# A change to a kernel

A Trainium2 kernel in raw Bass for eight cores. Each change is traced through the code before it is run; then its result is given, and at the end why.

## The inputs

From the reference program:

~~~python
D_MODEL = 1024
BATCH = 1
SEQ = 512
DEPTH = 1
MEM_LEN = 256
EPS = 1e-6
M_HEADS = 4
M_INNER = 2 * D_MODEL
M_HD = M_INNER // M_HEADS
M_CONV = 4
M_CHUNK = 128
A_HEADS = 8
A_QK = D_MODEL // 16
A_V = 2 * A_QK
A_WIDTH = A_HEADS * A_V
Q_BLOCK = 128
X_HEADS = 4
X_HD = D_MODEL // X_HEADS
X_WIDTH = X_HEADS * X_HD
REL_BUCKETS = 32
REL_MAX_DIST = 128
D_FF = 2816
N_BRANCH = 3
IN_SIZES = [M_INNER, M_INNER, M_HEADS, M_HEADS,
            A_HEADS * 2 * A_QK, A_HEADS * 2 * A_QK, A_WIDTH,
            X_WIDTH, N_BRANCH * D_MODEL]
IN_WIDTH = sum(IN_SIZES)
IN_SPLITS = [int(s) for s in np.cumsum(IN_SIZES)[:-1]]
kernel_name = 'hybrid_mlstm_diffattn_xattn_block'
~~~

The reference program's inputs, by name, type and shape, before any split over the cores:

~~~text
x: float32 [1, 512, 1024]
mem: float32 [1, 256, 1024]
positions: int32 [512]
rel_bias: float32 [32, 8]
ffn1_norm: float32 [1, 1024]
ffn1_w_gu: float32 [1, 1024, 5632]
ffn1_w_down: float32 [1, 2816, 1024]
mix_norm: float32 [1, 1024]
mem_norm: float32 [1, 1024]
w_in: float32 [1, 1024, 11272]
b_if: float32 [1, 8]
b_gate: float32 [1, 3072]
m_conv_w: float32 [1, 4, 2048]
m_conv_b: float32 [1, 2048]
m_wq: float32 [1, 4, 512, 512]
m_wk: float32 [1, 4, 512, 512]
m_wv: float32 [1, 4, 512, 512]
m_head_norm: float32 [1, 2048]
a_lam_q1: float32 [1, 64]
a_lam_k1: float32 [1, 64]
a_lam_q2: float32 [1, 64]
a_lam_k2: float32 [1, 64]
a_head_norm: float32 [1, 1024]
w_mem_kv: float32 [1, 1024, 2048]
w_branch_m: float32 [1, 2048, 1024]
w_branch_a: float32 [1, 1024, 1024]
w_branch_x: float32 [1, 1024, 1024]
w_out: float32 [1, 1024, 1024]
ffn2_norm: float32 [1, 1024]
ffn2_w_gu: float32 [1, 1024, 5632]
ffn2_w_down: float32 [1, 2816, 1024]
final_norm: float32 [1024]
~~~

## The kernel

This version passes the check below. Parts that the changes do not touch are left out, as marked.

~~~python
from contextlib import ExitStack
import numpy as np
import concourse.bass as bass
from concourse import mybir
F32 = mybir.dt.float32
F32R = mybir.dt.float32r
BF16 = mybir.dt.bfloat16
I32 = mybir.dt.int32
ALU = mybir.AluOpType
ACT = mybir.ActivationFunctionType
AX = mybir.AxisListType
CORES = 8
P = 128
S = 512
Q = S // CORES
OWN = slice(S - Q, S)
D = 1024
KD = D // P
NT = S // P
F = 2816
KF = F // P
COLS = 256
EPS = 1e-6
KB = 1024
MEM = 256
MT = MEM // P
M_HEADS = 4
M_INNER = 2 * D
M_HD = M_INNER // M_HEADS
MK = M_HD // P
XM = M_HEADS * MK
A_HEADS = 8
A_QK = 64
X_HEADS = 4
X_HD = D // X_HEADS
BUCKETS = 32
LAM_INIT = 0.2
M_SCALE = M_HD ** -0.5
A_SCALE = A_QK ** -0.5
X_SCALE = X_HD ** -0.5
HIDE = -1e30
KEYS4 = S // 4
QSTEP = 16
BSTEPS = Q // QSTEP
HALF = D // 2
C_XM, C_O, C_IF = 0, M_INNER, 2 * M_INNER
C_QA = C_IF + 2 * M_HEADS
C_KA, C_VA, C_QX, C_G = C_QA + D, C_QA + 2 * D, C_QA + 3 * D, C_QA + 4 * D
F_ROW = 32
GU = F // COLS
PARTS = ((0, 4), (4, 8), (8, GU))
LAST = len(PARTS) - 1
AHEAD = 2
HI_SLOTS, HI_LATER = 3, 2
def fill_blocks(h):
    if h + 1 < M_HEADS:
        return ("xm", 2 * (h + 1)), ("xm", 2 * (h + 1) + 1)
    return (("va", 0), ("va", 1)) if h + 1 == M_HEADS else (("va", 2), ("va", 3))
def next_fill(h):
    return fill_blocks(h + 1)[0] if h + 1 < M_HEADS else ("va", 2)
def fill_shape(name):
    return name, ("w_xm" if name[0] == "xm" else "w_va"), name[1], KD, COLS, True
def side_blocks(h):
    if h < 3:
        return [(("g", h, c), "w_g", 4 * h + c, 2, D, False) for c in range(4)]
    return [(("qa", c), "w_qa", c, 2, D, False) for c in range(4)]
def weight_blocks():
    order = []
    def split(name, tensor, index, kts=KD, cols=COLS):
        order.append((name, tensor, index, kts, cols, True))
    def plain(name, tensor, index, kts, cols):
        order.append((name, tensor, index, kts, cols, False))
    split(("gate1", 0), "gu1", 0)
# ... lines 74 to 120 left out
BLOCKS = weight_blocks()
NUMBER = {b[0]: n for n, b in enumerate(BLOCKS)}
SPLIT = [n for n, b in enumerate(BLOCKS) if b[5]]
SPLIT_NO = {n: i for i, n in enumerate(SPLIT)}
HALVED = [b[0] for b in BLOCKS if b[0][0] in ("down1", "xm", "va", "ka")]
HALF_NO = {name: i for i, name in enumerate(HALVED)}
def hi_slots():
    held = [-1] * HI_SLOTS
    out = []
    for i, n in enumerate(SPLIT):
        later = i - SPLIT_NO[NUMBER[("if", 0)]] - 1
        slot = i % HI_SLOTS if later < 0 else later % HI_LATER
        out.append((slot, held[slot]))
        held[slot] = n
    return out
HI = hi_slots()
SLOTS = ([(144 + 8 * i, None) for i in range(4)] + [(136, ("up1", 3)), (192, ("if", 0))]
         + [(120, ("xm", 2)), (128, ("xm", 2)), (88, ("ka", 0)), (96, ("ka", 0))]
         + [(16 + 8 * i, ("ka", 3)) for i in range(4)] + [(176 + 8 * i, ("ka", 3)) for i in range(2)]
         + [(80, ("bx", 2)), (64, ("ba", 0)), (48, ("ba", 0)), (56, ("ba", 0)), (72, ("ba", 0))])
def ring():
    held = [-1 if gate is None else NUMBER[gate] for _, gate in SLOTS]
    loads = [0] * len(SLOTS)
    out = []
    for n in range(len(BLOCKS)):
        slot = min((s for s in range(len(SLOTS)) if held[s] < n), key=lambda s: held[s])
        loads[slot] += 1
        out.append((slot, loads[slot], held[slot]))
        held[slot] = n
    return out
RING = ring()
TURNS = ["qx"]
for _h in range(M_HEADS):
    TURNS += [f"q{_h}"] + ([f"y{_h - 1}"] if _h else []) + [f"k{_h}"]
TURNS += [f"y{M_HEADS - 1}", "qa"]
TURN = {n: i for i, n in enumerate(TURNS)}
ROWS = [n for n in TURNS if n[0] != "y"]
ROW = {n: i for i, n in enumerate(ROWS)}
PAR = {}
_col = 0
for _name, _n in (("ffn1_norm", 8), ("mix_norm", 8), ("mem_norm", 8), ("ffn2_norm", 8),
                  ("m_head_norm", 16), ("a_head_norm", 8), ("m_conv_b", 16), ("m_conv_w", 64)):
    PAR[_name] = (_col, _n)
    _col += _n
PAR_COLS = _col
C_IDENT, C_FOLD, C_MASK = 0, P, 2 * P
CONST_COLS = 2 * P + Q
def build(nc, t):
    with ExitStack() as ctx:
        build_in(nc, t, ctx)
def build_in(nc, t, ctx):
    def sem(name):
        return ctx.enter_context(nc.semaphore(name))
    base = -(-nc.sbuf_base // 64) * 64
    def at(name, kb, shape, dtype=F32):
        return nc.alloc_sbuf_tensor_at(name, shape, dtype, offset=base + int(kb * KB))
    xT = at("xT", 0, [P, KD, S])
    h_hl = at("h_hl", 16, [P, 2, KD, S], F32R)
    act_hl = at("act_hl", 48, [P, 2, 8, S], F32R)
    mem_hl = at("mem_hl", 80, [P, 2, KD, MEM], F32R)
# ... lines 181 to 193 left out
    eps_c = at("eps_c", 116.75, [P, 1])
    tokc = at("tokc", 116.8125, [P, NT, M_HEADS])
    lam4 = at("lam4", 118.625, [A_QK, 4])
    bif = at("bif", 118.6875, [M_HEADS, 2])
# ... lines 198 to 237 left out
    xm_tok = at("xm_tok", 80.125, [P, NT, M_HD])
# ... lines 239 to 241 left out
    s_w = at("s_w", 102, [P, NT, Q])
    pv_f = at("pv_f", 103, [P, MK, Q])
# ... lines 244 to 271 left out
    bias_dram = nc.dram_tensor("bias_dram", [A_HEADS * 4, Q, KEYS4], F32, kind="Internal").ap()
    pair = [ctx.enter_context(nc.psum_tensor(f"pair{i}", [P, 2, S], F32)) for i in range(4)]
    def bank(b):
        return pair[b // 2][:, b % 2, :]
    def turned(b, tiles=MK):
        return bank(b)[:, 0:tiles * Q].rearrange("p (k q) -> p k q", q=Q)
    def pcol(name, k=0, n=1):
        return par[:, PAR[name][0] + k:PAR[name][0] + k + n]
    def half_rows(half):
        return slice(half * Q, (half + 1) * Q)
    def quarter(n):
        return slice(n * COLS, (n + 1) * COLS)
# ... lines 284 to 288 left out
    chain_d, chain_a = sem("chain_d"), sem("chain_a")
# ... lines 290 to 304 left out
    tok_made, y_tok_made, tok_turned, fm_made = sem("tok_made"), sem("y_tok_made"), sem("tok_turned"), sem("fm_made")
# ... lines 306 to 308 left out
    pv_ready, pv_made, den_made = sem("pv_ready"), sem("pv_made"), sem("den_made")
# ... lines 310 to 323 left out
    block = ctx.enter_context(nc.Block())
    def done(engine, name):
        engine.wait_ge(block_done, NUMBER[name] + 1)
    def tile_done(engine, name, j):
        if j == 0:
            engine.wait_ge(half_done, HALF_NO[name] + 1)
        else:
            done(engine, name)
# ... lines 332 to 335 left out
        for n, (name, tensor, index, kts, cols, _) in enumerate(BLOCKS):
# ... lines 337 to 343 left out
        for half in range(2):
# ... lines 345 to 348 left out
    def _(pool):
# ... lines 350 to 366 left out
        for half in range(2):
            pool.dma_start(g_sig[half_rows(half), :, :].rearrange("q b c -> q (b c)"),
                           t["b_gate"][half:half + 1, :].to_broadcast([Q, 3 * HALF])).then_inc(bg_loaded, 16)
        pool.memset(qa_bd[:, :, :], 0.0).then_inc(zeros_made, 1)
        pool.wait_ge(pv_ready, M_HEADS)
        for e in range(A_HEADS):
            if e >= 4:
# ... lines 374 to 379 left out
        for half in range(2):
# ... lines 381 to 385 left out
    def _(act):
        a = nc.scalar
        chain = [0]
        def link(ins):
            chain[0] += 1
            ins.then_inc(chain_a, 1)
            act.wait_ge(chain_a, chain[0])
        def hi(n):
            kts, cols = BLOCKS[n][3:5]
            slot, loads, _ = RING[n]
            i = SPLIT_NO[n]
            act.wait_ge(raw_loaded[slot], 16 * loads)
            hi_slot, before = HI[i]
            if before >= 0:
                act.wait_ge(block_done, before + 1)
            a.activation(w_hi[hi_slot][:, 0:kts * cols], w_raw[slot][:, 0:kts * cols], ACT.Copy)\
                .then_inc(hi_made, 1)
        def ahead(name):
            hi(SPLIT[SPLIT_NO[NUMBER[name]] + AHEAD])
        def hi_of(name):
            hi(NUMBER[name])
        def ln_table():
            link(a.activation(smalls[:, 49:50], eps_c[:, 0:1], ACT.Ln))
        def rsqrt_mean(ready, count, out, ln, src, n, made):
            ln_table()
            act.wait_ge(ready, count)
            link(a.activation(ln, src, ACT.Ln, bias=eps_c[:, 0:1], scale=1.0 / n))
            a.activation(out, ln, ACT.Exp, scale=-0.5).then_inc(made, 1)
# ... lines 414 to 422 left out
        for k in range(KD):
            act.wait_ge(h_f_made, k + 1)
            a.activation(h_hl[:, 0, k, :], act_f[:, k % 2, :], ACT.Copy).then_inc(h_hi_made, 1)
        hi(1)
        def bias_step(i):
            act.wait_ge(bias_summed, i + 1)
            if i:
                act.wait_ge(bias_stored, 64 * i)
            a.activation(bias_out[:, :], bank(7), ACT.Identity, bias=rb_base).then_inc(bias_made, 1)
        def mem_kv(c):
            done(act, ("mem", c))
            src = bank(c % 2).rearrange("p (j n) -> p j n", j=2)
            if c < 4:
                dst = k_x[:, 2 * c:2 * c + 2, :]
            else:
                dst = v_x[:, :, (c - 4) * COLS:(c - 3) * COLS]
            a.activation(dst, src, ACT.Copy).then_inc(mem_kv_made, 1)
        def gate_act(i):
            done(act, ("gate1", i))
            if i:
                act.wait_ge(act_made, i)
            a.activation(gate_s[:, :, :], pair[0][:, :, :], ACT.Silu).then_inc(gate_made, 1)
# ... lines 445 to 485 left out
        for c in range(3, 8):
            if c < 7:
                ahead(("mem", c))
            if c < 5:
                for k in range(4 * (c - 3), 4 * (c - 3) + 4):
                    act.wait_ge(h_f_made, KD + k + 1)
                    a.activation(h_hl[:, 0, k, :], act_f[:, k % 2, :], ACT.Copy).then_inc(h_hi_made, 1)
            mem_kv(c)
        def rows(name, src):
            i = ROW[name]
            if i >= 2:
                act.wait_ge(tok_turned, TURN[ROWS[i - 2]] + 1)
            a.activation(tok[i % 2][:, 0:src.shape[1]], src, ACT.Copy).then_inc(tok_made, 1)
        def tap3(x):
            h, e = divmod(x, MK)
            act.wait_ge(xm_made, x + 1)
            a.activation(xc[h % 2][:, e, :], xm_f[h % 2][:, e, 3:3 + S], ACT.Identity, bias=pcol("m_conv_b", x),
                         scale=pcol("m_conv_w", 16 * 3 + x)).then_inc(tap_made, 1)
        def silu(x):
            h, e = divmod(x, MK)
            act.wait_ge(conv_made, x + 1)
            a.activation(xc[h % 2][:, e, :], xc[h % 2][:, e, :], ACT.Silu).then_inc(silu_made, 1)
        def va_copy(c, j):
            tile_done(act, ("va", c), j)
            a.activation(va[:, 2 * j:2 * j + 2, c * COLS:(c + 1) * COLS],
                         bank(j).rearrange("p (s n) -> p s n", s=2), ACT.Copy).then_inc(va_made, 1)
        def token_major(h, st):
            act.wait_ge(xt_turned, NT * h + st + 1)
            a.activation(xm_tok[:, st, :], bank(2), ACT.Copy).then_inc(xt_made, 1)
        done(act, ("if", 0))
        a.activation(g_i[:, :], bank(4)[0:M_HEADS, :], ACT.Identity, bias=bif[:, 0:1])
# ... lines 517 to 520 left out
        a.activation(g_a[:, :], g_a[:, :], ACT.Ln, bias=ones[0:M_HEADS, 0:1]).then_inc(g_pre, 1)
        hi_of(("xm", 0))
        act.wait_ge(lam_summed, 1)
        a.activation(smalls[:, 2:4], bank(6)[:, 0:2], ACT.Exp).then_inc(lam_exp, 1)
        done(act, ("qx", 3))
        rows("qx", bank(3))
        hi_of(("xm", 1))
        act.wait_ge(g_rows_made, 1)
        a.activation(g_own[:, 1:3, :], g_own[:, 1:3, :], ACT.Exp).then_inc(g_em_made, 1)
# ... lines 530 to 538 left out
        tap3(2)
        hi_of(("xm", 2))
        act.wait_ge(x_turned, 1)
        a.activation(x_T[:, :, :, :].rearrange("p a b c -> p (a b c)"), bank(3), ACT.Copy).then_inc(x_T_made, 1)
# ... lines 543 to 547 left out
        def head_sq(h):
            done(act, ("wv", h))
            act.wait_ge(den_made, h + 1)
            a.activation(junk[:, :], bank(3)[:, 0:COLS], ACT.Square, scale=smalls[:, 36:37],
                         accum_out=smalls[:, 40:41]).then_inc(y_sq_made, 1)
        def head_rms(h):
            act.wait_ge(y_folded, h + 1)
            link(a.activation(smalls[:, 41:42], bank(7)[:, 386:387], ACT.Ln, bias=eps_c[:, 0:1], scale=1.0 / M_HD))
            a.activation(smalls[:, 42:43], smalls[:, 41:42], ACT.Exp, scale=-0.5).then_inc(rms_made, 1)
        for h in range(M_HEADS):
            f0, f1 = fill_blocks(h)
            more = h + 1 < M_HEADS
            x0 = MK * (h + 1)
            def after_tile(f, j):
                if more:
                    tap3(x0 + 2 * f + j)
                else:
                    va_copy(f, j)
            after_tile(0, 0)
            if h:
                head_sq(h - 1)
            if more:
                silu(x0)
            after_tile(0, 1)
            if h:
                head_rms(h - 1)
            done(act, ("wq", h))
            rows(f"q{h}", bank(5)[:, 0:COLS])
            if more:
                silu(x0 + 1)
            done(act, ("o", h, 1))
            if h:
                act.wait_ge(y_tok_made, h)
            a.activation(o_f[:, :], bank(4)[:, 0:COLS], ACT.Sigmoid).then_inc(o_made, 1)
            token_major(h, 0)
            done(act, ("wk", h))
            rows(f"k{h}", bank(5)[:, 0:COLS])
            token_major(h, 1)
            hi_of(f1)
            token_major(h, 2)
            if h < 3:
                act.wait_ge(g_added, h + 1)
                a.activation(g_sig[:, h, :], g_sig[:, h, :], ACT.Sigmoid).then_inc(g_sig_made, 1)
            else:
                done(act, ("qa", 3))
                rows("qa", bank(4))
            hi_of(next_fill(h))
            after_tile(1, 0)
            token_major(h, 3)
            if more:
                silu(x0 + 2)
            after_tile(1, 1)
            if more:
                silu(x0 + 3)
        def ka_copy(e):
            tile_done(act, ("ka", e // 2), e % 2)
            if e >= 4:
                act.wait_ge(a_scored, e - 3)
            a.activation(ka[e % 4][:, :], bank(0), ACT.Copy).then_inc(ka_made, 1)
        def exps(e):
            act.wait_ge(a_shifted, e + 1)
            a.activation(probs[e % 2][:, :], probs[e % 2][:, :], ACT.Exp, bias=smalls[:, 8 + e % 2:9 + e % 2],
                         scale=A_SCALE, accum_out=smalls[:, 10 + e % 2:11 + e % 2]).then_inc(a_exp, 1)
        def a_copy(e):
            act.wait_ge(a_turned, e + 1)
            a.activation(a_T[e % 2][:, :, :], turned(6 + e % 2), ACT.Copy).then_inc(a_T_made, 1)
        def a_square(n):
            act.wait_ge(a_out, 4 * n + 4)
            a.activation(o_sq[:, 4 * n:4 * n + 4, :].rearrange("p h q -> p (h q)"), bank(2 - 2 * n)[:, 0:COLS], ACT.Square)\
                .then_inc(a_sq_made, 1)
        def a_rms(n):
            flat = o_sq[:, 4 * n:4 * n + 4, :].rearrange("p h q -> p (h q)")
            act.wait_ge(a_summed, n + 1)
            link(a.activation(flat, bank(4 + 2 * n)[:, 0:COLS], ACT.Ln, bias=eps_c[:, 0:1], scale=1.0 / P))
            a.activation(flat, flat, ACT.Exp, scale=-0.5).then_inc(a_r_made, 1)
        hi_of(("va", 3))
        va_copy(2, 0)
        head_sq(M_HEADS - 1)
        va_copy(2, 1)
        head_rms(M_HEADS - 1)
        hi_of(("ka", 0))
        va_copy(3, 0)
        va_copy(3, 1)
        hi_of(("ka", 1))
        ka_copy(0)
        ka_copy(1)
        hi_of(("ka", 2))
        exps(0)
        exps(1)
        ka_copy(2)
        a_copy(0)
# ... lines 639 to 661 left out
        def mg_copy(n):
            act.wait_ge(mg_turned, n + 1)
            a.activation(mg[:, 4 * n:4 * n + 4, :], turned(6 + n), ACT.Copy).then_inc(mg_made, 1)
        def rms(first, out, made):
            for n in range(2):
                act.wait_ge(x2_made, first + n + 1)
                a.activation(m_t[:, quarter(n)], xo[:, quarter(n)], ACT.Square,
                             accum_out=smalls[:, 43 + n:44 + n]).then_inc(x2_sq_made, 1)
            ln_table()
            act.wait_ge(x2_folded, first // 2 + 1)
            link(a.activation(smalls[:, 45:46], bank(7)[:, 386:387], ACT.Ln, bias=eps_c[:, 0:1], scale=1.0 / D))
            a.activation(out, smalls[:, 45:46], ACT.Exp, scale=-0.5).then_inc(made, 1)
# ... lines 674 to 677 left out
        def act2_copy(i):
            act.wait_ge(act2_turned, i + 1)
            a.activation(act2_T[:, 2 * i:2 * i + 2, :], turned(2 + i % 2, 2), ACT.Copy).then_inc(act2_ready, 1)
# ... lines 681 to 691 left out
    def _(dve):
        v = nc.vector
        chain = [0]
        def link(ins):
            chain[0] += 1
            ins.then_inc(chain_d, 1)
            dve.wait_ge(chain_d, chain[0])
        def lo(n):
            kts, cols = BLOCKS[n][3:5]
            slot, i = RING[n][0], SPLIT_NO[n]
            dve.wait_ge(hi_made, i + 1)
            w = slice(0, kts * cols)
            v.tensor_tensor(w_lo[slot][:, w], w_raw[slot][:, w], w_hi[HI[i][0]][:, w].bitcast(F32), ALU.subtract)\
                .then_inc(lo_made, 1)
        def ahead(name):
            lo(SPLIT[SPLIT_NO[NUMBER[name]] + AHEAD])
        def lo_of(name):
            lo(NUMBER[name])
        def cols_bc(cols, tiles):
            return cols.unsqueeze(2).to_broadcast([P, tiles, Q])
# ... lines 712 to 746 left out
        def bias_step(i):
            if i >= 2:
                dve.wait_ge(bias_summed, i - 1)
            v.tensor_tensor(past[i % 2][:, :, :],
                            pq_s[:, i * QSTEP:(i + 1) * QSTEP].unsqueeze(2).to_broadcast([P, QSTEP, KEYS4]),
                            pk_s[:, :].unsqueeze(1).to_broadcast([P, QSTEP, KEYS4]), ALU.is_ge).then_inc(past_made, 1)
        def norm_all(gain, ready, k0, k1, base):
            def h_f(k):
                if k - k0 >= 2:
                    dve.wait_ge(ready, base + k - 1)
                elif k == k0 and base + k0:
                    dve.wait_ge(*((ready, base + k0) if k0 else (act_ready, GU)))
                v.scalar_tensor_tensor(out=act_f[:, k % 2, :], in0=xT[:, k, :], scalar=pcol(gain, k), in1=rinv[:, :],
                                       op0=ALU.mult, op1=ALU.mult).then_inc(h_f_made, 1)
# ... lines 761 to 823 left out
        def xm_copy(x):
            h, e = divmod(x, MK)
            tile_done(dve, ("xm", x // 2), x % 2)
            v.tensor_tensor(xm_f[h % 2][:, e, 3:3 + S], bank(x % 2), valid[:, :], ALU.mult).then_inc(xm_made, 1)
        def taps(x):
            h, e = divmod(x, MK)
            dve.wait_ge(tap_made, x + 1)
            for tap in range(3):
                ins = v.scalar_tensor_tensor(out=xc[h % 2][:, e, :], in0=xm_f[h % 2][:, e, tap:tap + S],
                                             scalar=pcol("m_conv_w", 16 * tap + x), in1=xc[h % 2][:, e, :],
                                             op0=ALU.mult, op1=ALU.add)
                if tap < 2:
                    link(ins)
            ins.then_inc(conv_made, 1)
        def turned_copy(name, dst, b=7, tiles=MK):
            dve.wait_ge(tok_turned, TURN[name] + 1)
            v.tensor_copy(dst, turned(b, tiles)).then_inc(fm_made, 1)
        link(v.memset(one_row[:, :], 1.0))
        link(v.tensor_scalar(g_pen[:, :], valid[0:M_HEADS, :], -1.0, -HIDE, ALU.add, ALU.mult))
# ... lines 843 to 850 left out
        link(v.tensor_tensor_scan(g_m[:, :], g_i[:, :], g_i[:, :], 0.0, ALU.max, ALU.max))
        link(v.tensor_scalar(g_own[:, 0, :], g_m[:, OWN], -1.0, None, ALU.mult))
        v.tensor_tensor(g_own[:, 1, :], g_own[:, 0, :], g_b[:, OWN], ALU.subtract)
        v.tensor_tensor(g_own[:, 2, :], g_own[:, 0, :], g_b[:, OWN], ALU.subtract).then_inc(g_rows_made, 1)
        lo_of(("xm", 0))
        lo_of(("xm", 1))
        xm_copy(0)
        turned_copy("qx", q_x[:, :, :], tiles=KD)
        taps(0)
        xm_copy(1)
        dve.wait_ge(x_scored, 1)
        link(v.tensor_reduce(smalls[:, 16:18], bank(3).rearrange("p (a m) -> p a m", a=2), AX.X, ALU.max))
        v.tensor_scalar(smalls[:, 18:20], smalls[:, 16:18], -X_SCALE, None, ALU.mult).then_inc(x_max, 1)
        taps(1)
        dve.wait_ge(x_exp, 1)
        link(v.reciprocal(smalls[:, 22:24], smalls[:, 20:22]))
        for p in range(2):
            ins = v.tensor_scalar(x_mix[:, p, :], ident, smalls[:, 22 + p:23 + p], None, ALU.mult)
        ins.then_inc(x_mixed, 1)
        dve.wait_ge(g_turned, 1)
        link(v.tensor_copy(tokc[:, :, :].rearrange("p s h -> p (s h)"), bank(7)[:, 0:NT * M_HEADS]))
        xm_copy(2)
        lo_of(("xm", 2))
        taps(2)
        dve.wait_ge(g_spread, 1)
        v.tensor_copy(em_c[:, :], bank(5)[:, 0:M_HEADS])
        for h in range(M_HEADS):
            for st in range(NT):
                src, c = bank(6)[:, h * Q:(h + 1) * Q], tokc[:, st, h:h + 1]
                if st < NT - 1:
                    ins = v.tensor_scalar(wT[:, h, st, :], src, c, None, ALU.add)
                else:
                    ins = v.scalar_tensor_tensor(out=wT[:, h, st, :], in0=src, scalar=c, in1=mask, op0=ALU.add,
                                                 op1=ALU.add)
        ins.then_inc(w_arg, 1)
        xm_copy(3)
        taps(3)
        link(v.memset(xm_f[1][:, :, 0:3], 0.0))
        dve.wait_ge(x_out, 1)
        v.tensor_copy(yx[:, :, :], turned(3, KD)).then_inc(yx_made, 1)
        link(v.tensor_tensor(smalls[:, 6:7], smalls[:, 3:4], smalls[:, 2:3], ALU.subtract))
        link(v.tensor_scalar(lamc[Q:P, :], smalls[Q:P, 6:7], -LAM_INIT, None, ALU.add))
        v.tensor_scalar(par[:, PAR_COLS:PAR_COLS + A_HEADS], pcol("a_head_norm", 0, A_HEADS), 1.0 - LAM_INIT, None,
                        ALU.mult)
        def pv_copy(h):
            dve.wait_ge(pv_ready, h + 1)
            v.tensor_copy(pv_f[:, :, :], bank(6)[:, COLS:].rearrange("p (s q) -> p s q", q=Q)).then_inc(pv_made, 1)
            den, d = bank(7)[:, 384:385], smalls[:, 38:39]
            link(v.scalar_tensor_tensor(out=d, in0=den, scalar=-1.0, in1=em_c[:, h:h + 1], op0=ALU.mult, op1=ALU.max))
            link(v.tensor_tensor(d, den, d, ALU.max))
            v.reciprocal(smalls[:, 36:37], d).then_inc(den_made, 1)
        def y_tok(h):
            dve.wait_ge(o_made, h + 1)
            dve.wait_ge(rms_made, h + 1)
            rr = smalls[:, 37:38]
            link(v.tensor_tensor(rr, smalls[:, 36:37], smalls[:, 42:43], ALU.mult))
            v.scalar_tensor_tensor(out=y_t[:, :], in0=bank(3)[:, 0:COLS], scalar=rr, in1=o_f[:, :], op0=ALU.mult,
                                   op1=ALU.mult).then_inc(y_tok_made, 1)
        def y_m(h):
            dve.wait_ge(tok_turned, TURN[f"y{h}"] + 1)
            v.tensor_tensor(ym[:, MK * h:MK * (h + 1), :], turned(7), cols_bc(pcol("m_head_norm", MK * h, MK), MK),
                            ALU.mult).then_inc(fm_made, 1)
        for h in range(M_HEADS):
            f0, f1 = fill_blocks(h)
            more = h + 1 < M_HEADS
            x0 = MK * (h + 1)
            if h:
                pv_copy(h - 1)
# ... lines 919 to 924 left out
            if more:
                taps(x0 + 1)
            turned_copy(f"q{h}", q_f[:, :, :])
            if h:
                y_m(h - 1)
            turned_copy(f"k{h}", qk_f[:, :, :])
            lo_of(f1)
            if h < 3:
                if h == 0:
                    dve.wait_ge(bg_loaded, 32)
                done(dve, ("g", h, 3))
                v.tensor_tensor(g_sig[:, h, :], bank(4), g_sig[:, h, :], ALU.add).then_inc(g_added, 1)
            lo_of(next_fill(h))
# ... lines 938 to 941 left out
            if h == 0:
                dve.wait_ge(w_made, 1)
            v.scalar_tensor_tensor(out=s_w[:, :, :], in0=turned(6), scalar=M_SCALE, in1=wT[:, h, :, :], op0=ALU.mult,
                                   op1=ALU.mult).then_inc(sw_made, 1)
            if more:
                xm_copy(x0 + 3)
                taps(x0 + 3)
        def shift(e):
            dve.wait_ge(a_scored, e + 1)
            dve.wait_ge(bias_loaded[e % 4], 32 * (e // 4 + 1))
            if e >= 2:
                dve.wait_ge(a_turned, e - 1)
            top = smalls[:, 12 + e % 2:13 + e % 2]
            link(v.tensor_tensor_reduce(probs[e % 2][:, :], bank(4 + e % 2), bias_sb[e % 4][:, :], 1.0, HIDE * 10,
                                        ALU.add, ALU.max, top))
            v.tensor_scalar(smalls[:, 8 + e % 2:9 + e % 2], top, -A_SCALE, None, ALU.mult).then_inc(a_shifted, 1)
        def mix(e):
            dve.wait_ge(a_exp, e + 1)
            r = smalls[:, 14 + e % 2:15 + e % 2]
            link(v.reciprocal(r, smalls[:, 10 + e % 2:11 + e % 2]))
            link(v.tensor_tensor(r, r, lamc[:, :], ALU.mult))
            v.tensor_scalar(a_mix[e % 2][:, :], stack, r, None, ALU.mult).then_inc(a_mixed, 1)
        def a_norm(n):
            r = slice(4 * n, 4 * n + 4)
            dve.wait_ge(a_r_made, n + 1)
            link(v.tensor_tensor(ya[:, r, :], turned(2 - 2 * n), o_sq[:, r, :], ALU.mult))
            v.tensor_tensor(ya[:, r, :], ya[:, r, :], cols_bc(par[:, PAR_COLS + 4 * n:PAR_COLS + 4 * n + 4], 4),
                            ALU.mult).then_inc(ya_made, 1)
# ... lines 970 to 974 left out
        dve.wait_ge(zeros_made, 1)
        dve.wait_ge(tok_turned, TURN["qa"] + 1)
        for half in range(2):
            r = half_rows(half)
            ins = v.tensor_copy(qa_bd[r, :, r], turned(7, A_HEADS)[r])
        ins.then_inc(fm_made, 1)
        lo_of(("ka", 1))
        for e in range(0, 2):
# ... lines 983 to 1023 left out
        for i in range(GU):
# ... lines 1025 to 1027 left out
            v.scalar_tensor_tensor(out=act2[i % 2][:, :], in0=bank(i % 2)[:, P:2 * P], scalar=smalls[:, 46:47],
                                   in1=gs2[i % 2][:, :], op0=ALU.mult, op1=ALU.mult).then_inc(act2_made, 1)
        done(dve, ("down2", GU - 1))
        dve.wait_ge(x2_made, 2)
        for n in range(2):
# ... lines 1033 to 1041 left out
    def _(pe):
        mm = nc.tensor.matmul
        def take(name):
            n = NUMBER[name]
            kts, cols = BLOCKS[n][3:5]
            slot, i = RING[n][0], SPLIT_NO[n]
            pe.wait_ge(lo_made, i + 1)
            return (w_hi[HI[i][0]][:, 0:kts * cols].rearrange("p (k c) -> p k c", c=cols),
                    w_lo[slot][:, 0:kts * cols].rearrange("p (k c) -> p k c", c=cols))
        def product(out, wh, wl, xh, xl, first, last):
            mm(out, wh, xh, start=first, stop=False)
            mm(out, wh, xl, start=False, stop=False)
            return mm(out, wl, xh, start=False, stop=last)
        def own(name, out, x, k0=0, first=True, last=True):
            n = NUMBER[name]
            kts, cols = BLOCKS[n][3:5]
            slot, loads, _ = RING[n]
            pe.wait_ge(raw_loaded[slot], 16 * loads)
            w = w_raw[slot][:, 0:kts * cols].rearrange("p (k h c) -> p k h c", k=kts, h=2)
            for k in range(kts):
                for half in range(2):
                    ins = mm(out[half_rows(half), :], x(k0 + k), w[:, k, half, :], start=first and k == 0,
                             stop=last and k == kts - 1, tile_position=(0, half * Q))
            ins.then_inc(block_done, 1)
        def h_tile(k):
            return h_own[:, k, :]
        def turn(name):
            n = TURN[name]
            if name[0] == "y":
                pe.wait_ge(y_tok_made, int(name[1]) + 1)
                src = y_t
            else:
                pe.wait_ge(tok_made, ROW[name] + 1)
                src = tok[ROW[name] % 2]
            if n:
                pe.wait_ge(fm_made, n)
            for j in range(4 if name in ("qx", "qa") else 2):
                ins = nc.tensor.transpose(bank(7)[:, j * P:(j + 1) * P], src[:, j * P:(j + 1) * P], ident)
            ins.then_inc(tok_turned, 1)
        def all_tokens(name, outs, x_hl, ready=None):
            wh, wl = take(name)
            kts = BLOCKS[NUMBER[name]][3]
            for k in range(kts):
                if ready:
                    pe.wait_ge(ready[0], ready[1] + k + 1)
                for j, out in enumerate(outs):
                    c = slice(j * P, (j + 1) * P)
                    ins = product(out, wh[:, k, c], wl[:, k, c], x_hl[:, 0, k, :], x_hl[:, 1, k, :], k == 0,
                                  k == kts - 1)
            ins.then_inc(block_done, 1)
        def tile_of(name, j, out, x_hl):
            wh, wl = take(name)
            kts = BLOCKS[NUMBER[name]][3]
            c = slice(j * P, (j + 1) * P)
            for k in range(kts):
                ins = product(out, wh[:, k, c], wl[:, k, c], x_hl[:, 0, k, :], x_hl[:, 1, k, :], k == 0, k == kts - 1)
            ins.then_inc(block_done if j else half_done, 1)
        def mem_block(c):
            if c < 2:
                pe.wait_ge(gate_made, GU)
            else:
                pe.wait_ge(mem_kv_made, c - 1)
            if c == 0:
                pe.wait_ge(mem_ready, KD)
            wh, wl = take(("mem", c))
            out = bank(c % 2).rearrange("p (j n) -> p j n", j=2)
            for j in range(2):
                r = slice(j * P, (j + 1) * P)
                for k in range(KD):
                    first, last = k == 0, k == KD - 1
                    xh, xl = mem_hl[:, 0, k, :], mem_hl[:, 1, k, :]
                    if c < 4:
                        ins = product(out[:, j, :], wh[:, k, r], wl[:, k, r], xh, xl, first, last)
                    else:
                        ins = product(out[:, j, :], xh[:, r], xl[:, r], wh[:, k, :], wl[:, k, :], first, last)
            ins.then_inc(block_done, 1)
        pe.wait_ge(consts_made, 3)
        for k in range(KD):
            if k % 2 == 0:
                pe.wait_ge(sq_made, k // 2 + 1)
            ins = mm(bank(4), ones[:, :], sq[:, k, :], start=k == 0, stop=k == KD - 1)
        ins.then_inc(sum_ready, 1)
        pe.wait_ge(pos_made, 1)
        mm(bank(6), sign_row[:, :], pos_r[:, :], start=True, stop=True).then_inc(pos_spread, 1)
        def bias_step(i):
            pe.wait_ge(past_made, i + 1)
            if i:
                pe.wait_ge(bias_made, i)
            for j in range(4):
                for part in range(3):
                    ins = mm(bank(7)[j * 32:(j + 1) * 32, :], step_b[part][:, :],
                             past[i % 2][:, 4 * j:4 * j + 4, :].rearrange("p q c -> p (q c)"), start=part == 0,
                             stop=part == 2, tile_position=(0, 32 * j))
            ins.then_inc(bias_summed, 1)
        def gate_block(i):
            if i:
                pe.wait_ge(gate_made, i)
            all_tokens(("gate1", i), [pair[0][:, j, :] for j in range(2)], h_hl, (h_ready, 0) if i == 0 else None)
        def mix_sum(m):
            if m == 0:
                pe.wait_ge(act_made, GU)
            pe.wait_ge(mix_sq_made, m + 1)
            mm(bank(2), ones[:, :], sqb[m % 2][:, :], start=m == 0, stop=m == KD - 1).then_inc(mix_summed, 1)
        gate_block(0)
        for p, (lo, hi) in enumerate(PARTS):
            for i in range(lo, hi):
                if i:
                    pe.wait_ge(act_made, i)
                all_tokens(("up1", i), [pair[1][:, j, :] for j in range(2)], h_hl)
                if i < BSTEPS:
                    bias_step(i)
                if i == 2:
                    pe.wait_ge(mem_sq_made, 1)
                    for k in range(KD):
                        ins = mm(bank(5)[:, 0:MEM], ones[:, :], mem_sq[:, k, :], start=k == 0, stop=k == KD - 1)
                    ins.then_inc(mem_summed, 1)
                if i + 1 < GU:
# ... lines 1159 to 1161 left out
            for m in range(KD):
# ... lines 1163 to 1169 left out
                if m == 0:
                    pe.wait_ge(act_ready, hi)
                tile_of(("down1", p, m // 2), m % 2, bank(4 + m % 4), act_hl)
                if p == LAST and m:
                    mix_sum(m - 1)
        mem_block(1)
        mix_sum(KD - 1)
        pe.wait_ge(x_added, KD * len(PARTS))
        for k in range(KD):
            half, j = k % 2, k // 2
            ins = mm(bank(6)[half_rows(half), j * P:(j + 1) * P], xT[:, k, OWN], ident, start=True, stop=True,
                     tile_position=(0, half * Q))
        ins.then_inc(xo_turned, 1)
        for c in range(2, 8):
            mem_block(c)
        def xm_tile(x):
            if x < 2:
                pe.wait_ge(mem_kv_made, 8)
            else:
                pe.wait_ge(xm_made, x - 1)
            tile_of(("xm", x // 2), x % 2, bank(x % 2), h_hl)
        def va_tile(c, j):
            if c:
                pe.wait_ge(va_made, 2 * (c - 1) + j + 1)
            else:
                pe.wait_ge(xm_made, XM - 1 + j)
            wh, wl = take(("va", c))
            for st in (2 * j, 2 * j + 1):
                out = bank(j)[:, st % 2 * COLS:(st % 2 + 1) * COLS]
                r = slice(st * P, (st + 1) * P)
                for k in range(KD):
                    ins = product(out, h_hl[:, 0, k, r], h_hl[:, 1, k, r], wh[:, k, :], wl[:, k, :], k == 0, k == KD - 1)
            ins.then_inc(block_done if j else half_done, 1)
        all_tokens(("if", 0), [bank(4)], h_hl, (h_ready, KD))
        pe.wait_ge(params_loaded, 80)
        pe.wait_ge(xo_made, 1)
        for j in range(2):
            ins = mm(bank(6)[:, j:j + 1], lam4[:, 2 * j:2 * j + 1].to_broadcast([A_QK, P]), lam4[:, 2 * j + 1:2 * j + 2],
                     start=True, stop=True)
        ins.then_inc(lam_summed, 1)
        pe.wait_ge(h_own_made, 1)
        for c in range(4):
            own(("qx", c), bank(3), h_tile, 2 * c, c == 0, c == 3)
        xm_tile(0)
        turn("qx")
        xm_tile(1)
        pe.wait_ge(fm_made, TURN["qx"] + 1)
        for h in range(X_HEADS):
            p, half = divmod(h, 2)
            for k in range(2):
                ins = mm(bank(3)[half_rows(half), p * MEM:(p + 1) * MEM], q_x[:, 2 * h + k, :],
                         k_x[:, 2 * h + k, :], start=k == 0, stop=k == 1, tile_position=(0, half * Q))
        ins.then_inc(x_scored, 1)
        pe.wait_ge(g_rows_made, 1)
        pe.wait_ge(lam_exp, 1)
        for st in range(NT):
            ins = nc.tensor.transpose(bank(7)[:, st * M_HEADS:(st + 1) * M_HEADS],
                                      g_i[:, st * P:(st + 1) * P], ident[0:M_HEADS, 0:M_HEADS])
        ins.then_inc(g_turned, 1)
        xm_tile(2)
        pe.wait_ge(x_mixed, 1)
        for p in range(2):
            for i in range(MT):
                c0 = (p * MT + i) * P
                ins = mm(bank(3)[:, c0:c0 + P], p_x[:, p, i * P:(i + 1) * P], x_mix[:, p, :], start=True, stop=True)
        ins.then_inc(x_turned, 1)
        pe.wait_ge(g_em_made, 1)
        for h in range(M_HEADS):
            mm(bank(6)[:, h * Q:(h + 1) * Q], ident[0:M_HEADS, h:h + 1].to_broadcast([M_HEADS, P]), g_own[:, 0, :],
               start=True, stop=True)
        mm(bank(5)[:, 0:M_HEADS], g_own[:, 1:3, :].rearrange("h c q -> h (c q)"), ident[0:M_HEADS, 0:M_HEADS],
           start=True, stop=True).then_inc(g_spread, 1)
        xm_tile(3)
        pe.wait_ge(x_T_made, 1)
        for h in range(X_HEADS):
            p, half = divmod(h, 2)
            for j in range(2):
                e = 2 * h + j
                for i in range(MT):
                    ins = mm(bank(3)[:, e * Q:(e + 1) * Q], v_x[:, i, e * P:(e + 1) * P],
                             x_T[:, p, i, half * Q:(half + 1) * Q], start=i == 0, stop=i == MT - 1)
        ins.then_inc(x_out, 1)
        def token_major(h, st):
            n = NT * h + st
            if n:
                pe.wait_ge(xt_made, n)
            for e in range(MK):
                ins = nc.tensor.transpose(bank(2)[:, e * P:(e + 1) * P],
                                          xm_f[h % 2][:, e, 3 + st * P:3 + (st + 1) * P], ident)
            ins.then_inc(xt_turned, 1)
        def head_num(h):
            if h == 0:
                pe.wait_ge(yx_made, 1)
            pe.wait_ge(pv_made, h + 1)
            own(("wv", h), bank(3)[:, 0:COLS], lambda k: pv_f[:, k, :])
        def head_fold(h):
            pe.wait_ge(y_sq_made, h + 1)
            mm(bank(7)[:, 386:387], fold, smalls[:, 40:41], start=True, stop=True).then_inc(y_folded, 1)
        for h in range(M_HEADS):
            def fill_tile(f, j):
                if h + 1 < M_HEADS:
                    xm_tile(MK * (h + 1) + 2 * f + j)
                else:
                    va_tile(f, j)
            fill_tile(0, 0)
            if h:
                head_num(h - 1)
            fill_tile(0, 1)
            if h:
                head_fold(h - 1)
            pe.wait_ge(silu_made, MK * (h + 1))
            if h == 0:
                pe.wait_ge(w_arg, 1)
            own(("wq", h), bank(5)[:, 0:COLS], lambda k: xc[h % 2][:, k, OWN])
            if h:
                pe.wait_ge(g_sig_made, h)
            for c in range(2):
                own(("o", h, c), bank(4)[:, 0:COLS], h_tile, 4 * c, c == 0, c == 1)
            turn(f"q{h}")
            token_major(h, 0)
            pe.wait_ge(fm_made, TURN[f"q{h}"] + 1)
            own(("wk", h), bank(5)[:, 0:COLS], lambda k: q_f[:, k, :])
            if h:
                turn(f"y{h - 1}")
            token_major(h, 1)
            pe.wait_ge(o_made, h + 1)
            for c, b in enumerate(side_blocks(h)):
                if c == 2:
                    turn(f"k{h}")
                    token_major(h, 2)
                own(b[0], bank(4), h_tile, 2 * c, c == 0, c == 3)
            fill_tile(1, 0)
            token_major(h, 3)
            pe.wait_ge(fm_made, TURN[f"k{h}"] + 1)
            for st in range(NT):
                for k in range(MK):
                    ins = mm(bank(6)[:, st * Q:(st + 1) * Q], xc[h % 2][:, k, st * P:(st + 1) * P], qk_f[:, k, :],
                             start=k == 0, stop=k == MK - 1)
            ins.then_inc(scored, 1)
            fill_tile(1, 1)
            pe.wait_ge(sw_made, h + 1)
            pe.wait_ge(xt_made, NT * (h + 1))
            for e in range(MK):
                for st in range(NT):
                    mm(bank(6)[:, (NT + e) * Q:(NT + e + 1) * Q], xm_tok[:, st, e * P:(e + 1) * P], s_w[:, st, :],
                       start=st == 0, stop=st == NT - 1)
            for half in range(2):
                for st in range(NT):
                    ins = mm(bank(7)[half_rows(half), 384:385], s_w[:, st, :], ones[:, 0:1], start=st == 0,
                             stop=st == NT - 1, tile_position=(0, half * Q))
            ins.then_inc(pv_ready, 1)
        def ka_tile(e):
            c, j = divmod(e, 2)
            if e:
                pe.wait_ge(ka_made, e)
            else:
                pe.wait_ge(va_made, 7)
            tile_of(("ka", c), j, bank(0), h_hl)
        def scores(e):
            pe.wait_ge(ka_made, e + 1)
            if e >= 2:
                pe.wait_ge(a_shifted, e - 1)
            mm(bank(4 + e % 2), qa_bd[:, e, :], ka[e % 4][:, :], start=True, stop=True).then_inc(a_scored, 1)
        def mixed(e):
            pe.wait_ge(a_mixed, e + 1)
            if e >= 2:
                pe.wait_ge(a_T_made, e - 1)
            for k in range(NT):
                ins = mm(bank(6 + e % 2)[:, k * Q:(k + 1) * Q], probs[e % 2][:, k * P:(k + 1) * P], a_mix[e % 2][:, :],
                         start=True, stop=True)
            ins.then_inc(a_turned, 1)
        def head_out(e):
            pe.wait_ge(a_T_made, e + 1)
            for k in range(NT):
                ins = mm(bank(2 - e // 4 * 2)[:, e % 4 * Q:(e % 4 + 1) * Q], va[:, k, e * P:(e + 1) * P], a_T[e % 2][:, k, :], start=k == 0,
                         stop=k == NT - 1)
            ins.then_inc(a_out, 1)
        def head_sum(n):
            pe.wait_ge(a_sq_made, n + 1)
            mm(bank(4 + 2 * n)[:, 0:COLS], ones[:, :], o_sq[:, 4 * n:4 * n + 4, :].rearrange("p h q -> p (h q)"),
               start=True, stop=True).then_inc(a_summed, 1)
        def bm_block(m):
            own(("bm", m), bank(3), lambda k: ym[:, k, :], 2 * m, m == 0, m == 7)
        def bx_block(c):
            own(("bx", c), bank(1), lambda k: yx[:, k, :], 2 * c, c == 0, c == 3)
        va_tile(2, 0)
        head_num(M_HEADS - 1)
        va_tile(2, 1)
        head_fold(M_HEADS - 1)
        va_tile(3, 0)
        turn(f"y{M_HEADS - 1}")
        va_tile(3, 1)
        turn("qa")
        ka_tile(0)
        bm_block(0)
        ka_tile(1)
        bm_block(1)
        pe.wait_ge(fm_made, TURN["qa"] + 1)
        scores(0)
        scores(1)
        ka_tile(2)
# ... lines 1371 to 1416 left out
        def turn_rows(b, src, n):
            for j in range(2):
                c = n * COLS + j * P
                ins = nc.tensor.transpose(bank(b)[:, j * P:(j + 1) * P], src[:, c:c + P], ident)
            return ins
# ... lines 1422 to 1431 left out
        def fold_x(first):
            pe.wait_ge(x2_sq_made, first + 2)
            for n in range(2):
                ins = mm(bank(7)[:, 386:387], fold, smalls[:, 43 + n:44 + n], start=n == 0, stop=n == 1)
            ins.then_inc(x2_folded, 1)
        def turn_act(i):
            pe.wait_ge(act2_made, i + 1)
            if i >= 2:
                pe.wait_ge(act2_ready, i - 1)
            nc.tensor.transpose(bank(2 + i % 2)[:, 0:P], act2[i % 2][:, :], ident).then_inc(act2_turned, 1)
# ... lines 1442 to 1457 left out
def column_blocks(w, cols):
    rows, n = w.shape
    return np.ascontiguousarray(w.reshape(rows // P, P, n // cols, cols).transpose(2, 1, 0, 3))
def halved(w):
    rows, n = w.shape
    return w.reshape(rows, n // (2 * P), 2, P).transpose(0, 2, 1, 3).reshape(rows, n)
def own_blocks(w, kts):
    rows, n = w.shape
    return np.ascontiguousarray(w.reshape(-1, kts, P, n).transpose(0, 2, 1, 3))
def head_blocks(w):
    return np.concatenate([own_blocks(halved(x), MK) for x in w])
def feature_major(a):
    return np.ascontiguousarray(a.T.reshape(-1, P, a.shape[0]).transpose(1, 0, 2))
def bucket_starts():
    n = np.arange(1, 256)
    large = 16 + (np.log(np.maximum(n, 1) / np.float32(16)) / np.log(128 / 16) * 16).astype(np.int32)
    bucket = np.where(n < 16, n, np.minimum(large, BUCKETS - 1))
    first = [0.5] + [float(n[np.argmax(bucket >= b)]) for b in range(1, BUCKETS)]
    return np.tile(np.array(first, np.float32), 4).reshape(P, 1)
def constants():
    slot, q = np.arange(P)[:, None], np.arange(Q)[None, :]
    eye, own = np.eye(P, dtype=np.float32), np.eye(Q, dtype=np.float32)
    hidden = np.where(slot <= P - Q + q, 0.0, HIDE).astype(np.float32)
    return np.concatenate([eye, np.tile(own, (2, 2)), hidden], axis=1)
def layer_arrays(a):
# ... lines 1483 to 1514 left out
    before = np.concatenate([rb[0:1], rb[:-1]])
    first = np.tile(np.repeat(rb[0], 4), 4).reshape(P, 1)
    out["rb"] = np.concatenate([np.tile(rb, (4, 1)), np.tile(before, (4, 1)), first, bucket_starts()], axis=1)
    return {n: np.ascontiguousarray(x) for n, x in out.items()}
def core_arrays(a, core):
    def rotated(x):
        return np.roll(x, -Q * (core + 1), axis=0)
    valid = (np.arange(S) >= S - Q * (core + 1)).astype(np.float32)
    return {"xT": feature_major(rotated(a["x"])), "pos": rotated(a["positions"]).reshape(1, S),
            "valid": np.ascontiguousarray(np.tile(valid, (P, 1)))}
def kernel(**inputs):
# ... lines 1526 to 1535 left out
    t = {name: nc.dram_tensor(f"in_{name}", x.shape, _mybir.dt.from_np(x.dtype), kind="ExternalInput").ap()
         for name, x in maps[0].items()}
    t["out"] = nc.dram_tensor("out", (Q, D), F32, kind="ExternalOutput").ap()
    build(nc, t)
    r = _run(nc, [{f"in_{n}": x for n, x in m.items()} for m in maps], core_ids=list(range(CORES)))
    rows = [r.results[core]["out"] for core in range(CORES)]
    return np.concatenate(rows).reshape(1, S, D)
~~~

## The check

Each version is built for the chip and then run in the instruction-level simulator with its race detector on. The run must end, and the outputs must be finite and agree with the reference within bounds. A version can fail by a data race, a semaphore race, a deadlock, NaN or inf, wrong values, a read of memory that it has not written, or a refusal by the build. The simulator fills memory that was never written with NaN and refuses most reads of bytes that still belong to an earlier tile.

## Change 1, to the kernel above

~~~diff
--- before.py
+++ after.py
@@ -151,7 +151,7 @@
 RING = ring()
 TURNS = ["qx"]
 for _h in range(M_HEADS):
-    TURNS += [f"q{_h}"] + ([f"y{_h - 1}"] if _h else []) + [f"k{_h}"]
+    TURNS += [f"q{_h}"] + ([f"y{_h - 1}"] if _h else []) + [f"k{_h}", f"p{_h}"]
 TURNS += [f"y{M_HEADS - 1}", "qa"]
 TURN = {n: i for i, n in enumerate(TURNS)}
 ROWS = [n for n in TURNS if n[0] != "y"]
@@ -563,6 +563,9 @@
                     tap3(x0 + 2 * f + j)
                 else:
                     va_copy(f, j)
+            if h:
+                act.wait_ge(pv_ready, h)
+                rows(f"p{h - 1}", bank(6)[:, COLS:])
             after_tile(0, 0)
             if h:
                 head_sq(h - 1)
@@ -588,9 +591,6 @@
             if h < 3:
                 act.wait_ge(g_added, h + 1)
                 a.activation(g_sig[:, h, :], g_sig[:, h, :], ACT.Sigmoid).then_inc(g_sig_made, 1)
-            else:
-                done(act, ("qa", 3))
-                rows("qa", bank(4))
             hi_of(next_fill(h))
             after_tile(1, 0)
             token_major(h, 3)
@@ -620,6 +620,10 @@
             act.wait_ge(a_summed, n + 1)
             link(a.activation(flat, bank(4 + 2 * n)[:, 0:COLS], ACT.Ln, bias=eps_c[:, 0:1], scale=1.0 / P))
             a.activation(flat, flat, ACT.Exp, scale=-0.5).then_inc(a_r_made, 1)
+        act.wait_ge(pv_ready, M_HEADS)
+        rows(f"p{M_HEADS - 1}", bank(6)[:, COLS:])
+        done(act, ("qa", 3))
+        rows("qa", bank(4))
         hi_of(("va", 3))
         va_copy(2, 0)
         head_sq(M_HEADS - 1)
@@ -894,11 +898,11 @@
                         ALU.mult)
         def pv_copy(h):
             dve.wait_ge(pv_ready, h + 1)
-            v.tensor_copy(pv_f[:, :, :], bank(6)[:, COLS:].rearrange("p (s q) -> p s q", q=Q)).then_inc(pv_made, 1)
             den, d = bank(7)[:, 384:385], smalls[:, 38:39]
             link(v.scalar_tensor_tensor(out=d, in0=den, scalar=-1.0, in1=em_c[:, h:h + 1], op0=ALU.mult, op1=ALU.max))
             link(v.tensor_tensor(d, den, d, ALU.max))
             v.reciprocal(smalls[:, 36:37], d).then_inc(den_made, 1)
+            turned_copy(f"p{h}", pv_f[:, :, :])
         def y_tok(h):
             dve.wait_ge(o_made, h + 1)
             dve.wait_ge(rms_made, h + 1)
@@ -1071,6 +1075,8 @@
                 pe.wait_ge(y_tok_made, int(name[1]) + 1)
                 src = y_t
             else:
+                if name[0] == "p":
+                    pe.wait_ge(den_made, int(name[1]) + 1)
                 pe.wait_ge(tok_made, ROW[name] + 1)
                 src = tok[ROW[name] % 2]
             if n:
@@ -1089,11 +1095,13 @@
                     ins = product(out, wh[:, k, c], wl[:, k, c], x_hl[:, 0, k, :], x_hl[:, 1, k, :], k == 0,
                                   k == kts - 1)
             ins.then_inc(block_done, 1)
-        def tile_of(name, j, out, x_hl):
+        def tile_of(name, j, out, x_hl, late=None):
             wh, wl = take(name)
             kts = BLOCKS[NUMBER[name]][3]
             c = slice(j * P, (j + 1) * P)
             for k in range(kts):
+                if late and k == kts - 3:
+                    late()
                 ins = product(out, wh[:, k, c], wl[:, k, c], x_hl[:, 0, k, :], x_hl[:, 1, k, :], k == 0, k == kts - 1)
             ins.then_inc(block_done if j else half_done, 1)
         def mem_block(c):
@@ -1182,19 +1190,21 @@
         ins.then_inc(xo_turned, 1)
         for c in range(2, 8):
             mem_block(c)
-        def xm_tile(x):
+        def xm_tile(x, late=None):
             if x < 2:
                 pe.wait_ge(mem_kv_made, 8)
             else:
                 pe.wait_ge(xm_made, x - 1)
-            tile_of(("xm", x // 2), x % 2, bank(x % 2), h_hl)
-        def va_tile(c, j):
+            tile_of(("xm", x // 2), x % 2, bank(x % 2), h_hl, late)
+        def va_tile(c, j, late=None):
             if c:
                 pe.wait_ge(va_made, 2 * (c - 1) + j + 1)
             else:
                 pe.wait_ge(xm_made, XM - 1 + j)
             wh, wl = take(("va", c))
             for st in (2 * j, 2 * j + 1):
+                if late and st % 2:
+                    late()
                 out = bank(j)[:, st % 2 * COLS:(st % 2 + 1) * COLS]
                 r = slice(st * P, (st + 1) * P)
                 for k in range(KD):
@@ -1260,18 +1270,18 @@
         def head_num(h):
             if h == 0:
                 pe.wait_ge(yx_made, 1)
-            pe.wait_ge(pv_made, h + 1)
+            pe.wait_ge(fm_made, TURN[f"p{h}"] + 1)
             own(("wv", h), bank(3)[:, 0:COLS], lambda k: pv_f[:, k, :])
         def head_fold(h):
             pe.wait_ge(y_sq_made, h + 1)
             mm(bank(7)[:, 386:387], fold, smalls[:, 40:41], start=True, stop=True).then_inc(y_folded, 1)
         for h in range(M_HEADS):
-            def fill_tile(f, j):
+            def fill_tile(f, j, late=None):
                 if h + 1 < M_HEADS:
-                    xm_tile(MK * (h + 1) + 2 * f + j)
+                    xm_tile(MK * (h + 1) + 2 * f + j, late)
                 else:
-                    va_tile(f, j)
-            fill_tile(0, 0)
+                    va_tile(f, j, late)
+            fill_tile(0, 0, (lambda: turn(f"p{h - 1}")) if h else None)
             if h:
                 head_num(h - 1)
             fill_tile(0, 1)
@@ -1309,10 +1319,12 @@
             fill_tile(1, 1)
             pe.wait_ge(sw_made, h + 1)
             pe.wait_ge(xt_made, NT * (h + 1))
-            for e in range(MK):
-                for st in range(NT):
-                    mm(bank(6)[:, (NT + e) * Q:(NT + e + 1) * Q], xm_tok[:, st, e * P:(e + 1) * P], s_w[:, st, :],
-                       start=st == 0, stop=st == NT - 1)
+            pv = bank(6)[:, COLS:].rearrange("p (j c) -> p j c", c=P)
+            for st in range(NT):
+                x_rows = xm_tok[:, st, :].rearrange("p (j a c) -> p a j c", a=2, c=P)
+                for half in range(2):
+                    mm(pv[half_rows(half), :, :], s_w[:, st, :], x_rows[:, half], start=st == 0, stop=st == NT - 1,
+                       tile_position=(0, half * Q))
             for half in range(2):
                 for st in range(NT):
                     ins = mm(bank(7)[half_rows(half), 384:385], s_w[:, st, :], ones[:, 0:1], start=st == 0,
@@ -1352,7 +1364,7 @@
             own(("bm", m), bank(3), lambda k: ym[:, k, :], 2 * m, m == 0, m == 7)
         def bx_block(c):
             own(("bx", c), bank(1), lambda k: yx[:, k, :], 2 * c, c == 0, c == 3)
-        va_tile(2, 0)
+        va_tile(2, 0, lambda: turn(f"p{M_HEADS - 1}"))
         head_num(M_HEADS - 1)
         va_tile(2, 1)
         head_fold(M_HEADS - 1)
~~~

### Trace

1. Hunks in order.
- `TURNS` gains `p{h}` after `k{h}`, so `TURN` and `ROWS` renumber.
- ACT adds `rows("p{h-1}", bank(6)[:, COLS:])` at the head of iterations 1 to 3. It drops the `qa` rows from h=3 and adds p3 and `qa` after the loop.
- DVE `pv_copy` drops the copy and its `pv_made`, and ends with `turned_copy("p{h}", pv_f)`.
- PE `turn` adds a `den_made` wait for p names.
- `tile_of`, `xm_tile`, `va_tile` and `fill_tile` gain `late`, and `head_num` waits on `fm_made`.
- The pv products now write two partition halves of bank 6, columns 256 to 511. `va_tile(2, 0)` carries the last turn.

2. Numbering. TURNS is now qx0, q0=1, k0=2, p0=3, q1=4, y0=5, k1=6, p1=7, q2=8, y1=9, k2=10, p2=11, q3=12, y2=13, k3=14, p3=15, y3=16, qa=17.
- PE issues qx; q0, k0; then p0 inside `fill_tile(0, 0)` of h=1, then q1, y0, k1. At h=3 it issues p2, q3, y2, k3, and after the loop p3, y3, qa. This equals TURNS.
- DVE increments `fm_made` in `pv_copy(h-1)`, q, y, k: the same order. Its tail sits partly in left-out lines 970 to 974, which are not guessed at.
- ACT writes rows qx, q0, k0, p0, q1, ..., k3, p3, qa, which equals ROWS.

3. Does `tok` get overwritten early? p0 has row index 3 and waits `tok_turned >= TURN["q0"]+1 = 2`; q0 (row 1) was the last user of tok[1]. p3 is row 12, in tok[0], and waits for q3, row 10: value 13. qa is row 13, in tok[1], and waits for k3: value 15. qa was row 9 before, also tok[1]. Both are closed by the wait in `rows`.

4. Values of the new product. `x_rows` splits 512 features as (j a c), so `x_rows[:, half]` is [128, 2, 128] holding features (2j+half)*128+c. The stationary `s_w[:, st, :]` is [128, 64], so the output is [64, 2, 128], matching `pv[half_rows(half), :, :]`. The transpose of block j puts feature c on partitions and half*64+q on columns, at column j*128+half*64+q = (2j+half)*64+q. `turned(7)` reads tile k=2j+half, so `pv_f[c, e, q]` is the sum over tokens for feature e*128+c. That is the earlier layout. `turn` takes two blocks for p, which covers 256 columns.

5. Can the interleaved groups clear each other? For each st the two halves alternate, with start at st=0. Half 0 writes partitions 0 to 63 and half 1 writes 64 to 127. The Trainium skill's PSUM page says `first_mm` clears the bank over only the 32-partition quadrants written. These are disjoint, so both groups keep their bits through st=3. The score columns 0 to 255 lose bits but not data, and DVE has read them before `sw_made`. The output is 256 fp32 columns in one bank; operands start at partition 0, and output starts 0 and 64 match `tile_position`.

6. Bank 6 accesses. ACT reads it after `pv_ready`, which rides on the last den matmul. The TensorE page says matmuls complete in program order, so all pv products have landed. The next PE write to bank 6 is the scores of the next head, issued after `turn(p)` waited for `tok_made`. DVE no longer reads the pv half. After h=3, `mixed(0)` also comes after `turn("p3")`. Closed by `pe.wait_ge(tok_made, ROW[name] + 1)`.

7. Bank 7. The den at column 384 is read by DVE while PE might transpose p into columns 0 to 255 of the same bank. The last den reader increments `den_made` only after two linked reads, and `turn` waits `den_made >= h+1`. `head_fold` writes column 386 later: PE passed `fm_made >= TURN[p]+1` in `head_num`, so the p copy has finished. ACT reads 386 in `head_rms`; the next turn, q_h, needs rows q_h, issued after a linked read. At the end y3 waits `y_tok_made`, which needs `rms_made`. No overlap remains.

8. Deadlock through `late`? At h=1 PE is in tile x=8, at k=5 of 8, waiting for `den_made` 1, `tok_made` 4 and `fm_made` 3. ACT reaches rows p0 after `silu(7)`, which needs `conv_made` 8; DVE supplies that at the end of h=0. DVE enters `pv_copy(0)` next, needs only `pv_ready` 1, then waits `tok_turned` 4, which PE gives mid tile. It does not need tile 8. At h=3 the late call falls at st=1 in bank 0, after one complete group. After the loop ACT waits `pv_ready` 4 before `hi_of(("va", 3))`. PE reaches that with va 0 and va 1, whose splits exist already; `va_tile(2, 0)` uses the va 2 split from `hi_of(next_fill(3))`. ACT then makes p3 and qa before `va_copy(2, 0)`, and neither depends on va 2.

9. Is the p turn inside an open bank 0 group harmful? It touches bank 7 only, so bank 0 bits stay. `late` in `tile_of` fires once at k=5, and in `va_tile` once, since only st=1 is odd. The lambda reads the current h at the call.

10. `pv_f` reuse: DVE writes head h after `tok_turned` of p_h, and PE ran wv of h-1 before that turn. `smalls[:, 36:37]` is still released by `den_made`, and `y_tok` reads it behind `rms_made`, which follows `den_made`. `s_w` is read by PE before `pv_ready`; the wait ahead of the next write lies in lines 938 to 941, left out, but the scores it multiplies come after these products on PE. `xm_tok` is rewritten after a later `xt_turned`.

11. The moved `qa` rows read bank 4. The next printed writer is `scores(0)`, behind `fm_made >= TURN["qa"]+1 = 18`, which follows the transpose of these rows. Nothing is overwritten.

12. Pool starts work after `pv_ready` 4, and p3 now uses tok[0] past that point. Whether tok[0] shares bytes with Pool's destination lies in left-out allocations. No printed line shows an alias. `pv_made` has no printed waiter left.

13. Forecast: no printed line gives a fault. The riskiest access is the p transpose into bank 7 beside the den read, closed by `pe.wait_ge(den_made, int(name[1]) + 1)`. What remains is the unseen placement of `tok`. A pass is expected.

Verdict before the run: it passes the check (chance of passing: 86 in 100).

### Result

The version passed the check. It also gave the right result on a Trainium2 chip.

## Why change 1 passed

A near version failed with a data race:

~~~text
PsumBankConflict: PSUM bank conflict (core 0): PE WRITE(pair3) and the earlier DVE READ(pair3) both use PSUM bank 7, partitions 0-31, and nothing orders them: the earlier instruction is DVE instruction #266 and engine PE is only synchronized with DVE instructions through #264.
Prior Instruction I-1803 : DVE TensorTensor wait:S[chain_d]>=52 out=[dt.float32@smalls_66_set+38:[[64, 128], [1, 1]]] in=[dt.float32@pair3_set+896:[[1024, 128], [1, 1]], dt.float32@smalls_66_set+38:[[64, 128], [1, 1]]] op=AluOpType.max  update:S[chain_d]++1
[cut]
~~~

From that version to this one:

~~~diff
--- before.py
+++ after.py
@@ -592,6 +592,4 @@
                 act.wait_ge(g_added, h + 1)
                 a.activation(g_sig[:, h, :], g_sig[:, h, :], ACT.Sigmoid).then_inc(g_sig_made, 1)
-            else:
-                pass
             hi_of(next_fill(h))
             after_tile(1, 0)
@@ -1078,4 +1076,6 @@
                 src = y_t
             else:
+                if name[0] == "p":
+                    pe.wait_ge(den_made, int(name[1]) + 1)
                 pe.wait_ge(tok_made, ROW[name] + 1)
                 src = tok[ROW[name] % 2]
~~~

The easiest place to break is bank 7. The den matmuls leave the denominator in column 384. DVE reads it twice in `pv_copy`: in the `scalar_tensor_tensor` with `in0=den`, then in `v.tensor_tensor(d, den, d, ALU.max)`. The new turn of `p{h}` makes PE write columns 0 to 255 of that bank. Its other waits do not cover those reads: `tok_made` counts ACT's copy out of bank 6, and `fm_made` counts DVE copies issued before `pv_copy`.

The line that orders them is `pe.wait_ge(den_made, int(name[1]) + 1)`. `den_made` rides on the reciprocal, which is issued after both den reads have completed through `link`.

The near version lacks that line. Its message names DVE instruction #266, a max reading `pair3_set+896`. That is 896 - 512 = column 384 of bank 7. PE was synchronized with DVE only through #264. The PE instruction is cut from the message. The only differing line that has an effect stands in the `p` branch of `turn`, and adding it removed the report, so the write it holds back is the transpose of a `p` row. The rule comes from the message and the Trainium skill's PSUM page: two engines on one bank and quadrant need an order, even at different columns.

In the kernel before the change, `head_fold` was the next bank 7 write, behind `y_sq_made`, and ACT had waited for `den_made` first.

The two pv halves keep their sums because they write different quadrants, and `start` clears only the quadrants written.

The trace in hindsight. The forecast was right, and step 7 decided it with the `den_made` wait. One phrase there is false: "The last den reader increments den_made". The increment is on `v.reciprocal(smalls[:, 36:37], d)`, which reads `d` in smalls. The last den reader is the max before it, which increments `chain_d` through `link`; the ordering holds all the same. The turn and row numbers in steps 2 and 3 and the counts in step 8 recount correctly.

Step 2 left the DVE tail to left-out lines, step 10 left the wait before `s_w` is rewritten to them, and step 12 left the placement of `tok` against Pool's destination open. The clean check shows that no race was reported at any of the three, and the separate chip run gave the right result.

To carry over. When a change adds a PE write to a PSUM bank where another engine still reads a small column, look for a wait that covers those reads, as `den_made` does here; a wait on the new write's source need not cover them, and one on copies issued before those reads does not.
